# A change to a kernel

A Trainium2 kernel in raw Bass. Each change is traced through the code before it is run; then its result is given, and at the end why.

## The inputs

From the reference program:

~~~python
D_MODEL = 1024
BATCH = 1
SEQ = 256
DEPTH = 2
N_META = 16
HEAD_DIM = 64
A_Q_HEADS = D_MODEL // HEAD_DIM
A_KV_HEADS = A_Q_HEADS // 4
IDX_HEADS = 8
IDX_DIM = 64
B_HEADS = D_MODEL // HEAD_DIM
D_FF = 4 * D_MODEL
BLOCK = 128
TOPK_MAX = 256
ROPE_THETA = 10000.0
EPS = 1e-6
N_A = DEPTH // 2
N_B = DEPTH - N_A
A_Q_W = A_Q_HEADS * HEAD_DIM
A_KV_W = A_KV_HEADS * HEAD_DIM
IDX_Q_W = IDX_HEADS * IDX_DIM
A_SPLITS = (A_Q_W, A_Q_W + A_KV_W, A_Q_W + 2 * A_KV_W,
            A_Q_W + 2 * A_KV_W + IDX_Q_W, A_Q_W + 2 * A_KV_W + IDX_Q_W + IDX_DIM)
A_IN_W = A_SPLITS[-1] + IDX_HEADS
B_W = B_HEADS * HEAD_DIM
KV_IN_W = 2 * B_W + B_HEADS
N_MIXERS = 2
N_CONV_LAYERS = (DEPTH + N_MIXERS - 1) // N_MIXERS
N_ATTN_LAYERS = DEPTH // N_MIXERS
CONV_WIDTH = 3
ATT_HEADS = 8
ATT_HEAD_DIM = D_MODEL // (2 * ATT_HEADS)
Q_BLOCK = 128
PEER_HEADS = 8
PEER_KEYS = 128
PEER_N_EXPERTS = PEER_KEYS * PEER_KEYS
PEER_TOPK = 16
PEER_QK_DIM = 256
PEER_HALF = PEER_QK_DIM // 2
def setup_inputs(seed=0):
    out = dict(first_inputs(seed))
    for name, value in second_inputs(seed + 1).items():
        if name != "x":
            out[name + "_2"] = value
    return out
def setup_inputs(seed=0):
    import zlib
    import numpy as np
    out = dict(_drawn_inputs(seed))
    spreads = {}
    factors = {'a_q_gain': 8.0,
     'a_k_gain': 8.0,
     'kv_norm': 6.09,
     'kv_k_gain': 8.0,
     'b_q_gain': 8.0,
     'attn_subln_g_2': 23.29}
    for name, (base, spread) in spreads.items():
        noise = np.random.default_rng([zlib.crc32(name.encode()), seed]).standard_normal(out[name].shape)
        drawn = base * np.exp(spread * noise) if base else spread * noise
        out[name] = __import__('jax').numpy.asarray(drawn.astype(out[name].dtype))
    for name, factor in factors.items():
        out[name] = (out[name] * factor).astype(out[name].dtype)
    return out
~~~

## The kernel

This version passes the check below. Parts that the changes do not touch are left out, as marked.

~~~python
import math
from contextlib import ExitStack
import numpy as np
import concourse.bass as bass
from concourse import mybir
F32 = mybir.dt.float32
F32R = mybir.dt.float32r
U32 = mybir.dt.uint32
ALU = mybir.AluOpType
ACT = mybir.ActivationFunctionType
AX = mybir.AxisListType
P = 128
D = 1024
KC = D // P
SEQ = 256
N_META = 16
T = SEQ + N_META
FF = 4 * D
HD = 64
HEADS = 16
TILE_N = 512
CPT = TILE_N // P
EPS = 1e-6
LN_EPS = 1e-5
NEG = -1.0e30
GONE = -3.0e38
TOPK = 64
# ... lines 28 to 39 left out
assert sum(sum(a) for a in AFTER_HEAD) == EARLY and EARLY % RING == 0
ROWS = [(0, N_META), (N_META, P), (N_META + P, P)]
G_KI, G_QI, G_KV, G_Q = 0, 1, 2, 3
G_AOUT = 5
G_W1 = [7, 32]
G_W2 = [15, 40]
G_F, G_BK, G_BV, G_BQ, G_BOUT = 23, 24, 26, 28, 30
G_CONV, G_COUT = 48, 54
G_QKV, G_WO = 60, 66
G_PQ = [56, 68]
N_TILES = 72
VEC = {}
def _vec_layout():
    at = 0
# ... lines 54 to 59 left out
N_VEC = _vec_layout()
TAB = {}
def _tab_layout():
    at = 0
# ... lines 64 to 69 left out
def build(nc, xT_in, w_stream, ada_w, tab_in, vec_in, alibi_in, subkeys, experts, lam_in, subln_in, out):
    ctx = ExitStack()
    with ctx:
        def sb(name, shape, dt=F32):
            return ctx.enter_context(nc.sbuf_tensor(name, shape, dt))
        def sem(name):
            return ctx.enter_context(nc.semaphore(name))
        def twin(name, shape, at):
            return nc.alloc_sbuf_tensor_at(name, shape, F32R, offset=at)
        at = -(-nc.sbuf_base // 32) * 32
        wring = sb("wring", [P, 2, KC, TILE_N])
        wlo = twin("wlo", [P, 2, KC, TILE_N], at)
        xT = sb("xT", [P, KC, T])
        whi = sb("whi", [P, KC, TILE_N], F32R)
        at = -(-nc.sbuf_base // 32) * 32
        hT = sb("hT", [P, KC, T])
        hTl = twin("hTl", [P, KC, T], at)
        hTh = sb("hTh", [P, KC, T], F32R)
        tab = sb("tab", [P, N_TAB])
        vec = sb("vec", [P, N_VEC])
# ... lines 90 to 95 stand in the diff
        arena_at = -(-nc.sbuf_base // 32) * 32
        arena = sb("arena", [P, ARENA])
        banks = [ctx.enter_context(nc.psum_tensor(f"bank{i}", [P, TILE_N], F32)) for i in range(8)]
# ... lines 99 to 114 left out
        def arena_twin(name, shape, start):
            return twin(name, shape, arena_at + 4 * start)
# ... lines 117 to 121 left out
        sqT = first(KC, T)
# ... lines 123 to 131 left out
        kA = m(2, T)
        vA = m(3, 256)
# ... lines 134 to 143 stand in the diff
        sq_pair = m(2, 2, T)
        m = carve(ATT)
        att_oB = carve(ATT)(3, D)
        kvl = arena_twin("kvl", [P, KC, T], m.at[0])
        kvT = m(KC, T)
        m = carve(ATT + 3 * D)
# ... lines 150 to 155 stand in the diff
        att_sm = m(4, T)
        att_p = m(4, T)
# ... lines 158 to 162 left out
        kvh = arena_twin("kvh", [P, KC, T], m.at[0])
# ... lines 164 to 166 left out
        fz = m(4, T)
# ... lines 168 to 196 left out
        xnT = m(KC, SEQ)
        sq2T = m(KC, SEQ)
        gbT = m(KC, SEQ)
        gcT = m(KC, SEQ)
        zT = m(KC, SEQ + 2)
        zcl = arena_twin("zcl", [P, KC, SEQ], m.at[0])
        zcT = m(KC, SEQ)
        zch = arena_twin("zch", [P, KC, SEQ], 4 * KC * SEQ)
# ... lines 205 to 209 left out
        hf = carve(3 * KC * SEQ)(KC, SEQ)
# ... lines 211 to 235 left out
        def table(name):
            at, n = TAB[name]
            return tab[:, at:at + n]
        def vcol(name, i=0, n=1):
            at, _ = VEC[name]
            return vec[:, at + i:at + i + n]
# ... lines 242 to 248 stand in the diff
        hi_done, lo_done = sem("hi_done"), sem("lo_done")
        hn_hi, hn_split, kv_hi, kv_split = sem("hn_hi"), sem("hn_split"), sem("kv_hi"), sem("kv_split")
        ot_split, h1_hi, h1_split = sem("ot_split"), sem("h1_hi"), sem("h1_split")
        mod_hi, mod_split, zc_hi, zc_split = sem("mod_hi"), sem("mod_split"), sem("zc_hi"), sem("zc_split")
        lin_done = sem("lin_done")
        sq_ready, ss_ready, rt_ready, hn_ready = sem("sq_ready"), sem("ss_ready"), sem("rt_ready"), sem("hn_ready")
        res_done = sem("res_done")
        dve_seq, act_seq, pool_seq = sem("dve_seq"), sem("act_seq"), sem("pool_seq")
# ... lines 257 to 263 stand in the diff
        relu_done, h1_done = sem("relu_done"), sem("h1_done")
        fz_done, fln_done, c_ready = sem("fz_done"), sem("fln_done"), sem("c_ready")
        ada_landed = [sem(f"ada_landed{s}") for s in range(2)]
        silu_done, ada_summed, ada_red, ada_ready = sem("silu_done"), sem("ada_summed"), sem("ada_red"), sem("ada_ready")
        mod_ready, xa_ready = sem("mod_ready"), sem("xa_ready")
        conv_copied, conv_z, conv_ready = sem("conv_copied"), sem("conv_z"), sem("conv_ready")
        xn_ready, mean_done, xc_done, sq2_done, var_done, rt2_done, ln_done = (
            sem("xn_ready"), sem("mean_done"), sem("xc_done"), sem("sq2_done"), sem("var_done"), sem("rt2_done"),
            sem("ln_done"))
# ... lines 273 to 280 left out
        d_qk, d_v, d_s, d_smd, d_nm, d_exp, d_ad, d_ptd, d_ptc, d_pvd, d_oc, d_sqd, d_ssd, d_rtd, d_on = (
            sem("d_qk"), sem("d_v"), sem("d_s"), sem("d_smd"), sem("d_nm"), sem("d_exp"), sem("d_ad"), sem("d_ptd"),
# ... lines 283 to 285 left out
        out_done = sem("out_done")
        items_a = [(r, i) for r in range(3) for i in range(HEADS)]
        items_b = [(r, i) for r in (1, 2) for i in range(HEADS)]
        items_all = [(0, n, r, i) for n, (r, i) in enumerate(items_a)] + [(1, n, r, i) for n, (r, i) in enumerate(items_b)]
        items_d = [(r, h) for r in range(2) for h in range(A_HEADS)]
        def head_of(layer, i):
            return (i % 4) * 4 + i // 4 if layer == 0 else i
# ... lines 293 to 304 stand in the diff
                    sp.dma_start(wring[:, s], w_stream[2 * p + s]).then_inc(w_landed[s], 16)
            sp.wait_ge(ln_done, 4 * KC)
            sp.dma_start(out, x2).then_inc(out_done, 16)
# ... lines 308 to 313 stand in the diff
            def ada_chunk(b, p, s, load):
# ... lines 315 to 367 left out
        def _(pe):
            mm = nc.tensor.matmul
            def parts(hi, lo, n0, n1):
                return lambda kc: (hi[:, kc, n0:n1], lo[:, kc, n0:n1])
# ... lines 372 to 377 left out
            def chunk(g, c, dst, rhs, ready=None):
                pe.wait_ge(lo_done, CPT * g + c + 1)
                for kc in range(KC):
                    if ready:
                        ready(kc)
# ... lines 383 to 389 stand in the diff
                    last.then_inc(lin_done, inc)
            def after(sem_, n):
                return lambda kc: pe.wait_ge(sem_, n + kc + 1)
# ... lines 393 to 400 stand in the diff
                items = items_a if layer == 0 else items_b
                base = 0 if layer == 0 else len(items_a)
                tiles0 = 0 if layer == 0 else 3
                def scores(n):
                    r, i = items[n]
                    q0, nq = ROWS[r]
# ... lines 407 to 409 left out
                    bank = banks[2 + n % 4][0:nq, 0:w]
                    if layer == 0:
                        j, g = i // 4, slice(32 * (i % 4), 32 * (i % 4) + 32)
                        mm(bank, qA[g, 2 * j, q0:w], kA[g, 0, 0:w], start=True, stop=False)
                        mm(bank, qA[g, 2 * j + 1, q0:w], kA[g, 1, 0:w], start=False, stop=True).then_inc(s_done, 1)
# ... lines 415 to 423 stand in the diff
                    pe.wait_ge(exp_done, base + n + 1)
                    if n >= 2 or layer:
                        pe.wait_ge(pt_copied, base + n - 1)
                    for kt in range(r + 1):
                        k0, nk = ROWS[kt]
                        last = nc.tensor.transpose(banks[6 + n % 2][0:nk, kt * P:kt * P + nq],
                                                   att_p[0:nq, n % 4, k0:k0 + nk], ident[0:nq, 0:nq])
                    last.then_inc(pt_done, 1)
                def values(n):
                    r, i = items[n]
                    q0, nq = ROWS[r]
# ... lines 435 to 468 left out
            def mlp(layer, n0):
# ... lines 470 to 488 left out
                for j in range(2):
                    for kb in range(4):
# ... lines 491 to 493 left out
                        for c in range(CPT):
# ... lines 495 to 499 left out
                            for kc in range(KC):
                                last = mm3(banks[c][:, 0:n], wparts(g, kc, c * P, (c + 1) * P),
                                           parts(h1h, h1l, 0, n)(kb * KC + kc), kb == 0 and kc == 0,
                                           kb == 3 and kc == KC - 1)
                            last.then_inc(lin_done, 1)
            def ada_reduce(b):
                pe.wait_ge(ada_summed, b + 1)
# ... lines 507 to 513 stand in the diff
            chunk(G_KI, 1, banks[1][:, 0:T], h_all)
            for r in (1, 2):
                q0, nq = ROWS[r]
# ... lines 517 to 586 left out
            def normed_chunks(g0, n0, w, rhs):
# ... lines 588 to 594 left out
                chunk_sums(n0 + 7)
            pe.wait_ge(fz_done, 1)
            normed_chunks(G_BK, 0, T, kv_all)
# ... lines 598 to 612 stand in the diff
            ada_reduce(2)
            norm_sums(3, N_META)
# ... lines 615 to 626 stand in the diff
                def slot(t, k, r):
                    base = SLOTS * (2 * layer + t)
                    pe.wait_ge(diag_ready, k * RING + (base + r + 1))
                    for b in range(2):
                        last = mm(banks[2 * t + b][:, :], diag[:, r], g_ring[:, r, D + b * TILE_N:D + (b + 1) * TILE_N],
                                  start=False, stop=False)
                    last.then_inc(slot_used[r], 1)
                def edges(t, start):
                    for b in range(2):
                        last = mm(banks[2 * t + b][:, :], table("zeros"), hrow[:, t, b * TILE_N:(b + 1) * TILE_N], start=start, stop=not start)
# ... lines 637 to 710 left out
            for x in range(4):
                for c in range(CPT):
                    if x:
                        pe.wait_ge(d_qk, 4 * (x - 1) + c + 1)
# ... lines 715 to 723 stand in the diff
                r, h = items_d[n]
# ... lines 725 to 776 left out
        def _(act):
            af = nc.scalar.activation
            seq = [0]
            def link(ins):
                seq[0] += 1
                ins.then_inc(act_seq, 1)
                act.wait_ge(act_seq, seq[0])
            def split_hi(g, c, free=0, p=0):
                if c == 0:
                    act.wait_ge(w_landed[g % 2], p * 16 + 16 * (g // 2 + 1))
                if g:
                    act.wait_ge(lin_done, p * (2 * CPT) + (CPT * (g - 1) + max(c + 1, free)))
                nc.scalar.copy(whi[:, :, c * P:(c + 1) * P], wring[:, g % 2, :, c * P:(c + 1) * P]).then_inc(hi_done, 1)
            def split_his(g, free=0):
                for c in range(CPT):
                    split_hi(g, c, free)
            def hi_parts(dst, src, n0, n1, ready, done, at):
# ... lines 794 to 803 stand in the diff
            def copy_turned(layer):
                n = 0 if layer == 0 else 6
                for r in ((0, 1, 2) if layer == 0 else (1, 2)):
                    q0, nq = ROWS[r]
                    for b in range(2):
                        act.wait_ge(ot_done, n + 1)
                        src = banks[6 + b][:, :].rearrange("p (c q) -> p c q", c=4)[:, :, 0:nq]
# ... lines 811 to 825 left out
            def relus(layer, n):
# ... lines 827 to 831 left out
                def two(p, s, wait):
                    for c in range(CPT):
# ... lines 834 to 836 left out
                        af(relu_buf[:, c, 0:n], banks[c][:, 0:n], ACT.Relu).then_inc(relu_done, 1)
# ... lines 838 to 842 left out
                with act.Fori(1, 4) as p:
# ... lines 844 to 856 stand in the diff
            nc.scalar.mul(wiA, banks[2][:, 0:16], IDX_HEADS ** -0.5 * HD ** -0.5).then_inc(wi_ready, 1)
            split_hi(1, 2, CPT)
            split_hi(1, 3, CPT)
            split_his(2)
            def pair_squares(n, g, b):
                act.wait_ge(lin_done, CPT * g + b + 1)
# ... lines 863 to 896 left out
            pair_root(4, T, 1.0 / HD, 0)
# ... lines 898 to 907 stand in the diff
            act.wait_ge(lin_done, CPT * G_F + CPT)
            split_his(G_BK, CPT)
            link(af(fz[0:16, 1], banks[0][0:16, 0:T], ACT.Abs, bias=vcol("f_bias")[0:16]))
            af(fz[0:16, 0], banks[0][0:16, 0:T], ACT.Identity, bias=vcol("f_bias")[0:16]).then_inc(fz_done, 1)
            link(af(fz[0:16, 2], fz[0:16, 1], ACT.Exp, scale=-1.0))
            af(fz[0:16, 2], fz[0:16, 2], ACT.Ln, bias=ones[0:16, 0:1]).then_inc(fln_done, 1)
            def chunk_square(n, g, c, w):
# ... lines 915 to 917 left out
                af(sq_k[:, n % 2, 0:w], banks[c][:, 0:w], ACT.Square).then_inc(pair_sq, 1)
            def chunk_roots(g0, n0, w, scale, eps):
                for x in range(8):
                    chunk_square(n0 + x, g0 + x // CPT, x % CPT, w)
                    split_hi(g0 + x // CPT + 1, x % CPT)
                    if x >= 1:
                        pair_root(5 + n0 + x - 1, w, scale, eps)
# ... lines 925 to 946 stand in the diff
                def gelu(t, k, r):
                    act.wait_ge(dot_done, k * RING + (SLOTS * (2 * layer + t) + r + 1))
                    af(gel8[:, r:r + 1], act8[:, r:r + 1], ACT.Gelu).then_inc(gelu_done, 1)
                def gate_exp(t, h0, h1, nth):
                    act.wait_ge(ts_shift, 3 * layer + nth)
                    af(ts_[:, t, h0:h1], ts_[:, t, h0:h1], ACT.Exp).then_inc(ts_exp, 1)
# ... lines 953 to 984 left out
                for t in range(2):
# ... lines 986 to 991 left out
                    for b in range(2):
                        nc.scalar.copy(frow[:, b * TILE_N:(b + 1) * TILE_N], banks[2 * t + b][:, :]).then_inc(f_copied, 1)
            hi_parts(hTh, hT, 0, SEQ, mod_ready, mod_hi, 0)
            for c in range(16):
                act.wait_ge(lin_done, CPT * G_CONV + c + 1)
                dst = gbT[:, c] if c < 8 else gcT[:, c - 8]
# ... lines 998 to 1013 stand in the diff
            act.wait_ge(lam_sum, 1)
            af(lexp, lsum, ACT.Exp).then_inc(lam_exp, 1)
            for c in range(16):
                act.wait_ge(lin_done, CPT * G_QKV + c + 1)
                dst = dq[:, c] if c < 8 else dk[:, c - 8]
# ... lines 1019 to 1028 stand in the diff
                if n < N:
                    r, h = items_d[n]
# ... lines 1031 to 1068 left out
        def _(dve):
            v = nc.vector
            seq = [0]
            def link(ins):
                seq[0] += 1
                ins.then_inc(dve_seq, 1)
                dve.wait_ge(dve_seq, seq[0])
            def mark(ins):
                seq[0] += 1
                ins.then_inc(dve_seq, 1)
            def settle():
                dve.wait_ge(dve_seq, seq[0])
            def split_lo(g, c, p=0):
                dve.wait_ge(hi_done, p * (2 * CPT) + (CPT * g + c + 1))
                cols = slice(c * P, (c + 1) * P)
                v.tensor_tensor(wlo[:, g % 2, :, cols], wring[:, g % 2, :, cols], whi[:, :, cols].bitcast(F32),
                                ALU.subtract).then_inc(lo_done, 1)
# ... lines 1086 to 1088 left out
            def lo_part(dst, src, hi, hi_sem, n, done):
                dve.wait_ge(hi_sem, n)
                v.tensor_tensor(dst, src, hi.bitcast(F32), ALU.subtract).then_inc(done, 1)
# ... lines 1092 to 1115 left out
            def residual(g0, n0, last_of_tile):
                for x in range(2):
                    for g in range(g0 + x * last_of_tile, g0 + (x + 1) * last_of_tile - 1):
                        split_los(g + 1)
                    for c in range(CPT):
                        g = g0 + x * last_of_tile + last_of_tile - 1
                        dve.wait_ge(lin_done, CPT * g + c + 1)
# ... lines 1123 to 1132 stand in the diff
                        w = q0 + nq
                        dve.wait_ge(s_done, base + n + 1)
# ... lines 1135 to 1137 left out
                        v.tensor_tensor_reduce(att_sm[0:nq, n % 4, 0:w], banks[2 + n % 4][0:nq, 0:w], bias, 1.0, -3.0e38,
                                               ALU.add, ALU.max, att_mx[0:nq, r, i:i + 1]).then_inc(sm_done, 1)
# ... lines 1140 to 1152 left out
                    if n >= 3:
# ... lines 1154 to 1156 left out
                        if i == HEADS - 1:
                            dve.wait_ge(pv_done, base + x + 1)
                            link(v.reciprocal(att_rs[0:nq, r], att_sum[0:nq, r]))
                            for b in range(2):
# ... lines 1161 to 1170 left out
                                ins = v.tensor_tensor(dst, src, inv, ALU.mult)
# ... lines 1172 to 1175 left out
            def squares(layer, n):
# ... lines 1177 to 1193 left out
                with dve.Fori(1, 4) as p:
                    two(p, 0, True)
# ... lines 1196 to 1202 stand in the diff
            rope(banks[0][:, 0:T], banks[1][:, 0:T], kiA[:, 0], kiA[:, 1], ki_roped)
            split_los(1)
            for j in range(2):
                dve.wait_ge(lin_done, CPT * G_QI + 2 * j + 2)
# ... lines 1207 to 1213 left out
            def ada_add(b):
                dve.wait_ge(ada_red, b + 1)
                link(v.tensor_tensor(adaM[:, b], banks[5][:, 0:24], vcol("ada_b", 24 * b, 24), ALU.add))
                v.tensor_scalar(adaM[:, b, 8:24], adaM[:, b, 8:24], 1.0, None, ALU.add).then_inc(ada_ready, 1)
# ... lines 1218 to 1228 left out
            for n in range(2 * IDX_HEADS):
# ... lines 1230 to 1233 left out
                    dve.wait_ge(logit_used, n)
                before = scoreA[:, r - 1, 0:w] if h else causal[:, T - w:T]
# ... lines 1236 to 1254 stand in the diff
                turned_lo(n, *ROWS[n // 2], n % 2)
            residual(G_AOUT, 0, 1)
            ada_add(0)
# ... lines 1258 to 1261 left out
            norm_scale(2, 0, [(kvT, kvh, kvl, "kv_norm", 0, kv_hi, kv_split, 0), (hT, hTh, hTl, "attn_norm", 8, hn_hi, hn_split, 16)])
            split_los(G_BK)
            dve.wait_ge(fz_done, 1)
# ... lines 1265 to 1271 stand in the diff
                    split_lo(g0 + x // CPT + 1, x % CPT)
                    dve.wait_ge(pair_rt, n + 1)
# ... lines 1274 to 1282 left out
            for n in range(4):
                turned_lo(6 + n, *ROWS[1 + n // 2], n % 2)
            residual(G_BOUT, N_META, 1)
            ada_add(2)
# ... lines 1287 to 1318 stand in the diff
                    dve.wait_ge(lin_done, CPT * g0 + k + 1)
                    v.scalar_tensor_tensor(xnT[:, k], banks[k % CPT][:, 0:SEQ], adaM[:, i, 16 + k:17 + k], xaT[:, k],
                                           ALU.mult, ALU.add).then_inc(xn_ready, 1)
# ... lines 1322 to 1356 left out
            def gate_shift(t, h0, h1):
                n = h1 - h0
                link(v.tensor_copy(gsum[:, 0:n], ts_[:, t, h0:h1, 0:1].rearrange("p h a -> p (h a)")))
                v.tensor_tensor(ts_[:, t, h0:h1], ts_[:, t, h0:h1], gsum[:, 0:n].unsqueeze(2).to_broadcast([P, n, PK]),
                                ALU.subtract).then_inc(ts_shift, 1)
            def gate_norm(layer, t, h0, h1, nth):
                n = h1 - h0
                dve.wait_ge(ts_exp, 3 * layer + nth)
                link(v.tensor_reduce(gsum[:, 0:n], ts_[:, t, h0:h1], AX.X, ALU.add))
                link(v.reciprocal(ginv[:, 0:n], gsum[:, 0:n]))
                link(v.tensor_tensor(gate[:, t, h0 * PK:h1 * PK].rearrange("p (h k) -> p h k", h=n), ts_[:, t, h0:h1],
# ... lines 1368 to 1374 stand in the diff
                                           act8[:, r:r + 1]).then_inc(dot_done, 1)
# ... lines 1376 to 1422 left out
                for t in range(2):
                    for k in range(KC):
                        dve.wait_ge(ft_done, 4 * layer + 2 * t + k // 4 + 1)
                        v.scalar_tensor_tensor(xnT[:, k, t * P:(t + 1) * P],
# ... lines 1427 to 1460 stand in the diff
            v.tensor_reduce(lsum, lprod, AX.X, ALU.add).then_inc(lam_sum, 1)
            link(v.tensor_scalar(sublns, subln, 1.0 - LAM_INIT, None, ALU.mult))
            dve.wait_ge(lam_exp, 1)
            link(v.tensor_tensor(lneg, lexp[:, 1:2], lexp[:, 0:1], ALU.subtract))
# ... lines 1465 to 1470 stand in the diff
                    r, h = items_d[n]
# ... lines 1472 to 1498 left out
            for r in range(2):
                dve.wait_ge(d_rtd, r + 1)
                link(v.reciprocal(d_ri[:, r], d_rt[:, r]))
                link(v.tensor_tensor(heads(d_o[:, r]), heads(d_o[:, r]),
                                     d_ri[:, r].unsqueeze(2).to_broadcast([P, A_HEADS, P]), ALU.mult))
                v.tensor_tensor(heads(d_o2[:, r]), heads(d_o[:, r]),
                                sublns.unsqueeze(1).to_broadcast([P, A_HEADS, P]), ALU.mult).then_inc(d_on, 1)
# ... lines 1506 to 1512 stand in the diff
    a = np.asarray(a).reshape(-1, KC, P)
# ... lines 1514 to 1518 left out
def _constants():
    tab = np.zeros((P, N_TAB), np.float32)
    def put(name, a):
        at, n = TAB[name]
        tab[:a.shape[0], at:at + n] = a
    part = np.arange(P)
# ... lines 1525 to 1539 left out
    alibi = np.stack([np.where(dist >= 0, -s * dist * np.float32(HD ** 0.5), NEG) for s in slopes], 1).astype(np.float32)
# ... lines 1541 to 1569 left out
    vec = np.zeros((P, N_VEC), f32)
    def put(name, a):
        at, n = VEC[name]
# ... lines 1573 to 1578 left out
    for name, src in (("gain_q", "a_q_gain"), ("gain_k", "a_k_gain")):
# ... lines 1580 to 1586 left out
    tab, alibi = _constants()
# ... lines 1588 to 1609 left out
~~~

## The check

Each version is built for the chip and then run in the instruction-level simulator with its race detector on. The run must end, and the outputs must be finite and agree with the reference within bounds. A version can fail by a data race, a semaphore race, a deadlock, NaN or inf, wrong values, a read of memory that it has not written, or a refusal by the build. The simulator fills memory that was never written with NaN and refuses most reads of bytes that still belong to an earlier tile.

## Change 1, to the kernel above

~~~diff
--- before.py
+++ after.py
@@ -90,6 +90,9 @@
         alibi = sb("alibi", [P, A_HEADS, SEQ])
         adaM = sb("adaM", [P, 4, 24])
         c_silu = sb("c_silu", [P, KC])
+        warm = sb("warm", [P, 1])
+        ident_r = sb("ident_r", [P, P], F32R)
+        negsel_r = sb("negsel_r", [P, 16], F32R)
         rt = sb("rt", [P, 2, T])
         rinv = sb("rinv", [P, 2, T])
         ARENA = 28 * 1024
@@ -134,10 +137,10 @@
         wiA = m(16)
         maskA = m(2, T)
         top8 = m(8)
+        scoreA = m(2, T)
         att_oA = carve(m.at[0])(3, D)
         qiA = m(4, T)
         kiA = m(2, T)
-        scoreA = m(2, T)
         reluA = m(2, T)
         rope_t = m(4, T)
         pairn = m(2, T)
@@ -150,6 +153,10 @@
         kB = m(8, T)
         qB = m(8, SEQ)
         cT = m(T)
+        cth = arena_twin("cth", [P, T], m.at[0])
+        m(T)
+        ctl = arena_twin("ctl", [P, T], m.at[0])
+        m(T)
         vB = m(3, D)
         att_o = [att_oA, att_oB]
         m = carve(m.at[0])
@@ -242,7 +249,7 @@
         ident, ones = table("ident"), table("ones")
         causal = table("causal")
         x2 = xT[:, :, N_META:T]
-        const_landed = sem("const_landed")
+        x_landed, const_landed, alibi_landed = sem("x_landed"), sem("const_landed"), sem("alibi_landed")
         lam_landed = sem("lam_landed")
         sk_landed = sem("sk_landed")
         w_landed = [sem(f"w_landed{s}") for s in range(2)]
@@ -257,7 +264,7 @@
         ki_roped, wi_ready, qi_roped, v_ready = sem("ki_roped"), sem("wi_ready"), sem("qi_roped"), sem("v_ready")
         pair_sq, pair_ss, pair_rt, pair_done = sem("pair_sq"), sem("pair_ss"), sem("pair_rt"), sem("pair_done")
         logit_done, logit_relu, logit_used = sem("logit_done"), sem("logit_relu"), sem("logit_used")
-        mask_ready = sem("mask_ready")
+        ident_ready = sem("ident_ready")
         s_done, sm_done, nmx_done, exp_done = sem("s_done"), sem("sm_done"), sem("nmx_done"), sem("exp_done")
         pt_done, pt_copied, pv_done = sem("pt_done"), sem("pt_copied"), sem("pv_done")
         o_copied, ot_done, ot_copied = sem("o_copied"), sem("ot_done"), sem("ot_copied")
@@ -293,12 +300,11 @@
         block = ctx.enter_context(nc.Block())
         @block.sync
         def _(sp):
-            sp.dma_start(xT[:, :, :], xT_in).then_inc(const_landed, 16)
+            sp.dma_start(xT[:, :, :], xT_in).then_inc(x_landed, 16)
+            sp.dma_start(vec[:, :], vec_in).then_inc(const_landed, 16)
             sp.dma_start(tab[:, :], tab_in).then_inc(const_landed, 16)
-            sp.dma_start(vec[:, :], vec_in).then_inc(const_landed, 16)
             for s in range(2):
                 sp.dma_start(wring[:, s], w_stream[s]).then_inc(w_landed[s], 16)
-            sp.dma_start(alibi[:, :, :], alibi_in).then_inc(const_landed, 16)
             with sp.Fori(1, N_TILES // 2) as p:
                 for s in range(2):
                     sp.wait_ge(lin_done, p * (2 * CPT) + (s - 1) * CPT)
@@ -308,6 +314,7 @@
             sp.wait_ge(out_done, 16)
         @block.gpsimd
         def _(pool):
+            pool.wait_ge(w_landed[1], 16)
             for s in range(2):
                 pool.dma_start(ada_ring[:, s], ada_w[s]).then_inc(ada_landed[s], 16)
             pool.wait_ge(silu_done, 1)
@@ -383,7 +390,7 @@
                     last = mm3(dst, wparts(g, kc, c * P, (c + 1) * P), rhs(kc), kc == 0, kc == KC - 1)
                 last.then_inc(lin_done, 1)
             def rows(g, c0, n, dst, lhs, inc):
-                pe.wait_ge(lo_done, CPT * g + CPT)
+                pe.wait_ge(lo_done, CPT * g + -(-(c0 + n) // P))
                 for kc in range(KC):
                     last = mm3(dst, lhs(kc), wparts(g, kc, c0, c0 + n), kc == 0, kc == KC - 1)
                 if inc:
@@ -393,8 +400,8 @@
             def norm_sums(i, n0):
                 if i:
                     pe.wait_ge(ada_ready, i)
-                pe.wait_ge(sq_ready, i + 1)
                 for kc in range(KC):
+                    pe.wait_ge(sq_ready, 8 * i + kc + 1)
                     last = mm(banks[4][:, 0:T - n0], ones[:, 0:P], sqT[:, kc, n0:T], start=kc == 0, stop=kc == KC - 1)
                 last.then_inc(ss_ready, 1)
             def attention(layer):
@@ -415,9 +422,11 @@
                     else:
                         g = slice(64 * (i % 2), 64 * (i % 2) + 64)
                         mm(bank, qB[g, i // 2, q0 - N_META:w - N_META], kB[g, i // 2, 0:w], start=True, stop=False)
-                        mm(bank, cT[0:16, q0:w], ident[0:16, i:i + 1].to_broadcast([16, w]), start=False, stop=False)
-                        mm(bank, table("negsel")[0:16, i:i + 1].to_broadcast([16, nq]), cT[0:16, 0:w], start=False,
-                           stop=True).then_inc(s_done, 1)
+                        for part in (cth, ctl):
+                            mm(bank, part[0:16, q0:w], ident_r[0:16, i:i + 1].to_broadcast([16, w]), start=False, stop=False)
+                            last = mm(bank, negsel_r[0:16, i:i + 1].to_broadcast([16, nq]), part[0:16, 0:w], start=False,
+                                      stop=part is ctl)
+                        last.then_inc(s_done, 1)
                 def turn(n):
                     r, i = items[n]
                     q0, nq = ROWS[r]
@@ -507,7 +516,7 @@
                 for n in range(24):
                     last = mm(banks[5][:, n:n + 1], ada_acc[:, n], ones[:, 0:1], start=True, stop=True)
                 last.then_inc(ada_red, 1)
-            pe.wait_ge(const_landed, 64)
+            pe.wait_ge(const_landed, 32)
             norm_sums(0, 0)
             h_all = parts(hTh, hTl, 0, T)
             chunk(G_KI, 0, banks[0][:, 0:T], h_all, after(hn_split, 0))
@@ -598,15 +607,19 @@
             pe.wait_ge(pair_done, 5 + 8)
             for x in range(2):
                 g = G_BV + x
-                for r, (q0, nq) in enumerate(ROWS):
-                    if x:
-                        pe.wait_ge(v_ready, 3 + r + 1)
-                    rows(g, 0, TILE_N, banks[r][0:nq, :], parts(kvh, kvl, q0, q0 + nq), (1, 1, 2)[r])
+                for half in range(2):
+                    c0 = half * TILE_N // 2
+                    for r, (q0, nq) in enumerate(ROWS):
+                        if x and half == 0:
+                            pe.wait_ge(v_ready, 3 + r + 1)
+                        rows(g, c0, TILE_N // 2, banks[r][0:nq, c0:c0 + TILE_N // 2], parts(kvh, kvl, q0, q0 + nq),
+                             ((0, 0, 2), (1, 0, 1))[half][r])
             pe.wait_ge(v_ready, 9)
             pe.wait_ge(hn_split, 24)
             normed_chunks(G_BQ, 8, SEQ, parts(hTh, hTl, N_META, T))
             pe.wait_ge(pair_done, 5 + 16)
             pe.wait_ge(c_ready, 1)
+            pe.wait_ge(ident_ready, 2)
             attention(1)
             pe.wait_ge(ot_split, 10)
             out_proj(G_BOUT, SEQ, parts(hTh, hTl, N_META, T), 16)
@@ -615,12 +628,14 @@
             mlp(1, N_META)
             ada_reduce(3)
             def layer_norm(i):
-                pe.wait_ge(xn_ready, (8, 24, 32, 48)[i])
+                if i == 0:
+                    pe.wait_ge(ada_ready, 4)
                 for kc in range(KC):
+                    pe.wait_ge(xn_ready, (0, 16, 24, 40)[i] + kc + 1)
                     last = mm(banks[4][:, 0:SEQ], table("ones_mean"), xnT[:, kc], start=kc == 0, stop=kc == KC - 1)
                 last.then_inc(mean_done, 1)
-                pe.wait_ge(sq2_done, i + 1)
                 for kc in range(KC):
+                    pe.wait_ge(sq2_done, 8 * i + kc + 1)
                     last = mm(banks[5][:, 0:SEQ], table("ones_mean"), sq2T[:, kc], start=kc == 0, stop=kc == KC - 1)
                 last.then_inc(var_done, 1)
             def peer_layer(layer):
@@ -715,9 +730,12 @@
                     chunk(G_QKV + x, c, banks[c][:, 0:SEQ], h2, after(mod_split, 16) if x == 0 and c == 0 else None)
             for x in range(2):
                 g = G_QKV + 4 + x
-                for t in range(2):
-                    pe.wait_ge(d_qk, 12 + 2 * x + t + 1)
-                    rows(g, 0, TILE_N, banks[2 * x + t][:, :], parts(hTh, hTl, t * P, (t + 1) * P), 2)
+                for half in range(2):
+                    c0 = half * TILE_N // 2
+                    for t in range(2):
+                        pe.wait_ge(d_qk, 12 + 2 * x + t + 1)
+                        rows(g, c0, TILE_N // 2, banks[2 * x + t][:, c0:c0 + TILE_N // 2], parts(hTh, hTl, t * P, (t + 1) * P),
+                             ((0, 2), (1, 1))[half][t])
             pe.wait_ge(d_qk, 16)
             pe.wait_ge(d_v, 4)
             def d_scores(n):
@@ -794,10 +812,18 @@
                 for kc in range(KC):
                     act.wait_ge(ready, at + kc + 1)
                     nc.scalar.copy(dst[:, kc, n0:n1], src[:, kc, n0:n1]).then_inc(done, 1)
+            def norm_squares(i, n0, chunks):
+                for kc in chunks:
+                    if i:
+                        act.wait_ge(res_done, 8 * (i - 1) + kc + 1)
+                    af(sqT[:, kc, n0:T], xT[:, kc, n0:T], ACT.Square).then_inc(sq_ready, 1)
+            def last_tile(g, i, n0):
+                norm_squares(i, n0, range(CPT))
+                for c in range(CPT):
+                    norm_squares(i, n0, [CPT + c])
+                    split_hi(g + 1, c)
             def norm_root(i, n0):
-                if i:
-                    act.wait_ge(res_done, 8 * i)
-                af(sqT[:, :, n0:T], xT[:, :, n0:T], ACT.Square).then_inc(sq_ready, 1)
+                af(warm[:, :], vcol("eps", 0), ACT.Sqrt)
                 act.wait_ge(ss_ready, i + 1)
                 af(rt[:, 0, 0:T - n0], banks[4][:, 0:T - n0], ACT.Sqrt, scale=1.0 / D,
                    bias=vcol("eps", 0)).then_inc(rt_ready, 1)
@@ -844,13 +870,17 @@
                     two(p, 0, True)
                     two(p, 1, True)
                 hidden_hi(0, 31)
-                for g in range(G_W2[layer], G_W2[layer] + 8):
+                for g in range(G_W2[layer], G_W2[layer] + 7):
                     split_his(g + 1)
-            act.wait_ge(const_landed, 64)
-            af(c_silu[:, :], vcol("c", 0, KC), ACT.Silu).then_inc(silu_done, 1)
+            act.wait_ge(x_landed, 16)
+            norm_squares(0, 0, range(KC))
+            act.wait_ge(const_landed, 32)
+            nc.scalar.copy(ident_r[:, :], ident).then_inc(ident_ready, 1)
+            nc.scalar.copy(negsel_r[:, :], table("negsel")).then_inc(ident_ready, 1)
             split_his(0)
             norm_root(0, 0)
             hi_parts(hTh, hT, 0, T, hn_ready, hn_hi, 0)
+            af(c_silu[:, :], vcol("c", 0, KC), ACT.Silu).then_inc(silu_done, 1)
             split_hi(1, 0)
             split_hi(1, 1)
             act.wait_ge(lin_done, CPT * G_KI + 4)
@@ -898,10 +928,11 @@
             attention(0)
             copy_turned(0)
             split_his(G_AOUT + 1)
-            split_his(G_AOUT + 2)
+            last_tile(G_AOUT + 1, 1, 0)
             norm_root(1, 0)
             hi_parts(hTh, hT, 0, T, hn_ready, hn_hi, 8)
             relus(0, T)
+            last_tile(G_W2[0] + 7, 2, 0)
             norm_root(2, 0)
             hi_parts(kvh, kvT, 0, T, hn_ready, kv_hi, 16)
             hi_parts(hTh, hT, 0, T, hn_ready, hn_hi, 24)
@@ -925,22 +956,29 @@
                 pair_root(5 + n0 + 7, w, scale, eps)
             chunk_roots(G_BK, 0, T, 1.0 / HD, 0)
             for x in range(2):
+                split_hi(G_BV + x + 1, 0, 2)
+                split_hi(G_BV + x + 1, 1, 2)
                 for r, (q0, nq) in enumerate(ROWS):
-                    act.wait_ge(lin_done, CPT * (G_BV + x) + (1, 2, 4)[r])
-                    if r == 2:
-                        split_his(G_BV + x + 1, CPT)
+                    act.wait_ge(lin_done, CPT * (G_BV + x) + (3, 4, 4)[r])
+                    if r == 1:
+                        split_hi(G_BV + x + 1, 2, CPT)
+                        split_hi(G_BV + x + 1, 3, CPT)
                     nc.scalar.copy(vB[0:nq, r, x * TILE_N:(x + 1) * TILE_N], banks[r][0:nq, :]).then_inc(v_ready, 1)
             chunk_roots(G_BQ, 8, SEQ, 1.0, 1)
             attention(1)
             copy_turned(1)
             split_his(G_BOUT + 1)
-            split_his(G_BOUT + 2)
+            last_tile(G_BOUT + 1, 3, N_META)
             norm_root(3, N_META)
             hi_parts(hTh, hT, N_META, T, hn_ready, hn_hi, 32)
             relus(1, SEQ)
+            split_his(G_W2[1] + 8)
+            act.dma_start(alibi[:, :, :], alibi_in).then_inc(alibi_landed, 16)
             def layer_norm(i):
-                act.wait_ge(xc_done, i + 1)
-                af(sq2T[:, :, :], xnT[:, :, :], ACT.Square).then_inc(sq2_done, 1)
+                for kc in range(KC):
+                    act.wait_ge(xc_done, 8 * i + kc + 1)
+                    af(sq2T[:, kc], xnT[:, kc], ACT.Square).then_inc(sq2_done, 1)
+                af(warm[:, :], vcol("eps", 0), ACT.Sqrt)
                 act.wait_ge(var_done, i + 1)
                 af(rt[:, 0, 0:SEQ], banks[5][:, 0:SEQ], ACT.Sqrt, bias=vcol("eps", 2)).then_inc(rt2_done, 1)
             def peer_layer(layer):
@@ -998,16 +1036,18 @@
                 nc.scalar.copy(dst, banks[c % CPT][:, 0:SEQ]).then_inc(conv_copied, 1)
                 split_hi(G_CONV + c // CPT + 1, c % CPT)
             split_his(G_CONV + 5)
-            split_his(G_CONV + 6)
-            act.wait_ge(conv_z, 8)
-            hi_parts(zch, zcT, 0, SEQ, conv_ready, zc_hi, 0)
+            for kc in range(KC):
+                if kc < CPT:
+                    split_hi(G_CONV + 6, kc)
+                act.wait_ge(conv_ready, kc + 1)
+                nc.scalar.copy(zch[:, kc], zcT[:, kc]).then_inc(zc_hi, 1)
             split_his(G_COUT + 1)
             split_his(G_COUT + 2)
             layer_norm(0)
             act.dma_start(skT, subkeys[0]).then_inc(sk_landed, 16)
             peer_layer(0)
             layer_norm(1)
-            act.wait_ge(ln_done, 16)
+            act.wait_ge(ln_done, 9)
             act.dma_start(lam4, lam_in).then_inc(lam_landed, 16)
             act.dma_start(subln, subln_in).then_inc(lam_landed, 16)
             hi_parts(hTh, hT, 0, SEQ, mod_ready, mod_hi, 16)
@@ -1019,10 +1059,13 @@
                 nc.scalar.copy(dst, banks[c % CPT][:, 0:SEQ]).then_inc(d_qk, 1)
                 split_hi(G_QKV + c // CPT + 1, c % CPT)
             for x in range(2):
+                split_hi(G_QKV + 5 + x, 0, 2)
+                split_hi(G_QKV + 5 + x, 1, 2)
                 for t in range(2):
-                    act.wait_ge(lin_done, CPT * (G_QKV + 4 + x) + 2 * t + 2)
+                    act.wait_ge(lin_done, CPT * (G_QKV + 4 + x) + t + 3)
                     if t:
-                        split_his(G_QKV + 5 + x, CPT)
+                        split_hi(G_QKV + 5 + x, 2, CPT)
+                        split_hi(G_QKV + 5 + x, 3, CPT)
                     nc.scalar.copy(dv[:, t, x * TILE_N:(x + 1) * TILE_N], banks[2 * x + t][:, :]).then_inc(d_v, 1)
             N = len(items_d)
             for n in range(N + 2):
@@ -1123,10 +1166,20 @@
                         k = CPT * x + c
                         v.tensor_tensor(xT[:, k, n0:T], banks[c][:, 0:T - n0], xT[:, k, n0:T], ALU.add).then_inc(res_done, 1)
                         split_lo(g + 1, c)
+            def select_keys(r):
+                w = sum(ROWS[r])
+                s = scoreA[:, r - 1, 0:w]
+                for _ in range(TOPK // 8):
+                    link(v.max(top8, s))
+                    link(v.match_replace(s, top8, s, GONE))
+                link(v.tensor_scalar(maskA[:, r - 1, 0:w], s, GONE / 2, NEG, ALU.is_gt, ALU.mult))
+                link(v.tensor_tensor(maskA[:, r - 1, 0:w], maskA[:, r - 1, 0:w], causal[:, T - w:T], ALU.add))
             def attention(layer):
                 items = items_a if layer == 0 else items_b
                 base = 0 if layer == 0 else len(items_a)
                 for n in range(len(items) + 3):
+                    if layer == 0 and n == HEADS + 8:
+                        select_keys(2)
                     if n < len(items):
                         r, i = items[n]
                         q0, nq = ROWS[r]
@@ -1196,7 +1249,8 @@
                     two(p, 1, True)
                 hidden_lo(0, 30)
                 hidden_lo(0, 31)
-            dve.wait_ge(const_landed, 64)
+            dve.wait_ge(x_landed, 16)
+            dve.wait_ge(const_landed, 32)
             split_los(0)
             norm_scale(0, 0, [(hT, hTh, hTl, "attn_norm", 0, hn_hi, hn_split, 0)])
             dve.wait_ge(lin_done, CPT * G_KI + 2)
@@ -1236,19 +1290,13 @@
                 v.scalar_tensor_tensor(scoreA[:, r - 1, 0:w], reluA[:, n % 2, 0:w], wiA[:, 8 * (r - 1) + h:8 * (r - 1) + h + 1],
                                        before, ALU.mult, ALU.add).then_inc(logit_used, 1)
             dve.wait_ge(logit_used, 2 * IDX_HEADS)
-            for r in (1, 2):
-                w = sum(ROWS[r])
-                s = scoreA[:, r - 1, 0:w]
-                for _ in range(TOPK // 8):
-                    link(v.max(top8, s))
-                    link(v.match_replace(s, top8, s, GONE))
-                link(v.tensor_scalar(maskA[:, r - 1, 0:w], s, GONE / 2, NEG, ALU.is_gt, ALU.mult))
-                link(v.tensor_tensor(maskA[:, r - 1, 0:w], maskA[:, r - 1, 0:w], causal[:, T - w:T], ALU.add))
             for n in range(1, 5):
                 pair_norm(n, 2 * ((n - 1) % 2), "gain_q", qA[:, 2 * n - 2], qA[:, 2 * n - 1])
                 if n < 3:
                     split_lo(4, 2 * n - 2)
                     split_lo(4, 2 * n - 1)
+                if n == 2:
+                    select_keys(1)
             split_los(5)
             attention(0)
             for n in range(6):
@@ -1265,7 +1313,9 @@
             link(v.tensor_scalar(fz[0:16, 3], fz[0:16, 0], 0.0, None, ALU.min))
             dve.wait_ge(fln_done, 1)
             link(v.tensor_tensor(fz[0:16, 3], fz[0:16, 3], fz[0:16, 2], ALU.subtract))
-            v.tensor_tensor_scan(cT[0:16], ones[0:16, 0:T], fz[0:16, 3], 0.0, ALU.mult, ALU.add).then_inc(c_ready, 1)
+            link(v.tensor_tensor_scan(cT[0:16], ones[0:16, 0:T], fz[0:16, 3], 0.0, ALU.mult, ALU.add))
+            link(v.tensor_copy(cth[0:16], cT[0:16]))
+            v.tensor_tensor(ctl[0:16], cT[0:16], cth[0:16].bitcast(F32), ALU.subtract).then_inc(c_ready, 1)
             def chunk_norms(g0, n0, w, gain, dst):
                 for x in range(8):
                     n = 5 + n0 + x
@@ -1287,32 +1337,36 @@
             norm_scale(3, N_META, [(hT, hTh, hTl, "mlp_norm", 8, hn_hi, hn_split, 24)])
             squares(1, SEQ)
             residual(G_W2[1], N_META, 4)
-            ada_add(3)
-            dve.wait_ge(ada_ready, 4)
-            dve.wait_ge(res_done, 32)
-            def modulate(i, dst):
-                for c in range(KC + 2):
-                    if c < KC:
-                        v.tensor_scalar(dst[:, c, 0:SEQ], x2[:, c], adaM[:, i, 8 + c:9 + c], adaM[:, i, c:c + 1], ALU.mult,
-                                        ALU.add).then_inc(mod_ready, 1)
-                    if c >= 2:
-                        k = c - 2
-                        lo_part(hTl[:, k, 0:SEQ], dst[:, k, 0:SEQ], hTh[:, k, 0:SEQ], mod_hi, 8 * i + k + 1, mod_split)
-            def layer_norm(i):
+            dve.wait_ge(ada_ready, 3)
+            def modulate_chunk(i, dst, c):
+                v.tensor_scalar(dst[:, c, 0:SEQ], x2[:, c], adaM[:, i, 8 + c:9 + c], adaM[:, i, c:c + 1], ALU.mult,
+                                ALU.add).then_inc(mod_ready, 1)
+            def modulate_lo(i, dst, c):
+                lo_part(hTl[:, c, 0:SEQ], dst[:, c, 0:SEQ], hTh[:, c, 0:SEQ], mod_hi, 8 * i + c + 1, mod_split)
+            def layer_norm(i, dst=None):
                 dve.wait_ge(xn_ready, (8, 24, 32, 48)[i])
                 dve.wait_ge(mean_done, i + 1)
-                mean = banks[4][:, 0:SEQ].unsqueeze(1).to_broadcast([P, KC, SEQ])
-                v.tensor_tensor(xnT, xnT, mean, ALU.subtract).then_inc(xc_done, 1)
+                for c in range(KC):
+                    v.tensor_tensor(xnT[:, c], xnT[:, c], banks[4][:, 0:SEQ], ALU.subtract).then_inc(xc_done, 1)
                 dve.wait_ge(rt2_done, i + 1)
                 link(v.reciprocal(rinv[:, 0, 0:SEQ], rt[:, 0, 0:SEQ]))
-                dve.wait_ge(xc_done, i + 1)
-                for c in range(KC):
-                    mark(v.scalar_tensor_tensor(xnT[:, c], xnT[:, c], vcol("ln_g", 8 * i + c), rinv[:, 0, 0:SEQ], ALU.mult,
-                                                ALU.mult))
-                settle()
-                for c in range(KC):
-                    v.tensor_scalar(x2[:, c], xnT[:, c], vcol("ln_b", 8 * i + c), None, ALU.add).then_inc(ln_done, 1)
-                dve.wait_ge(ln_done, 8 * i + 8)
+                dve.wait_ge(xc_done, 8 * i + 8)
+                scaled = []
+                for n in range(KC + 4):
+                    if n < KC:
+                        mark(v.scalar_tensor_tensor(xnT[:, n], xnT[:, n], vcol("ln_g", 8 * i + n), rinv[:, 0, 0:SEQ], ALU.mult,
+                                                    ALU.mult))
+                        scaled.append(seq[0])
+                    if 1 <= n < KC + 1:
+                        c = n - 1
+                        dve.wait_ge(dve_seq, scaled[c])
+                        v.tensor_scalar(x2[:, c], xnT[:, c], vcol("ln_b", 8 * i + c), None, ALU.add).then_inc(ln_done, 1)
+                    if 2 <= n < KC + 2:
+                        dve.wait_ge(ln_done, 8 * i + n - 1)
+                        if dst is not None:
+                            modulate_chunk(i + 1, dst, n - 2)
+                    if n >= 4 and dst is not None:
+                        modulate_lo(i + 1, dst, n - 4)
             def mixer_residual(i, g0, n_before):
                 link(v.tensor_scalar(xaT, x2, ALPHA, None, ALU.mult))
                 for k in range(KC):
@@ -1368,7 +1422,6 @@
                                      ginv[:, 0:n].unsqueeze(2).to_broadcast([P, n, PK]), ALU.mult))
             def peer_layer(layer):
                 i = 2 * layer + 1
-                modulate(i, hf)
                 def dot(t, k, r):
                     dve.wait_ge(g_landed[r], k * 16 + (16 * (SLOTS // RING * (2 * layer + t)) + 16))
                     v.tensor_tensor_reduce(g_ring[:, r, 0:D], g_ring[:, r, 0:D], hrow[:, t], 1.0, 0.0, ALU.mult, ALU.add,
@@ -1427,34 +1480,47 @@
                                                banks[4 + 2 * t + k // 4][:, (k % 4) * P:(k % 4 + 1) * P],
                                                adaM[:, i, 16 + k:17 + k], xa2[:, k, t * P:(t + 1) * P], ALU.mult,
                                                ALU.add).then_inc(xn_ready, 1)
-            modulate(0, hT)
+            for n in range(KC + 2):
+                if n < KC:
+                    dve.wait_ge(res_done, 24 + n + 1)
+                    modulate_chunk(0, hT, n)
+                if n >= 2:
+                    modulate_lo(0, hT, n - 2)
+            ada_add(3)
+            dve.wait_ge(ada_ready, 4)
             link(v.memset(zT[:, :, 0:2], 0.0))
             for g in range(G_CONV + 1, G_CONV + 5):
                 split_los(g)
-            for c in range(KC):
-                dve.wait_ge(lin_done, CPT * G_CONV + 16 + c + 1)
-                dve.wait_ge(conv_copied, 16)
-                v.tensor_tensor(zT[:, c, 2:SEQ + 2], banks[c % CPT][:, 0:SEQ], gcT[:, c], ALU.mult).then_inc(conv_z, 1)
-                split_lo(G_CONV + 5 + c // CPT, c % CPT)
-            dve.wait_ge(conv_z, 8)
-            for c in range(KC):
-                mark(v.tensor_scalar(zcT[:, c], zT[:, c, 0:SEQ], vcol("conv_w", c), None, ALU.mult))
-            for tap in (1, 2):
-                settle()
-                for c in range(KC):
-                    mark(v.scalar_tensor_tensor(zcT[:, c], zT[:, c, tap:tap + SEQ], vcol("conv_w", 8 * tap + c), zcT[:, c],
-                                                ALU.mult, ALU.add))
-            settle()
-            for c in range(KC + 2):
-                if c < KC:
+            dve.wait_ge(conv_copied, 16)
+            tap_done = {}
+            for n in range(KC + 6):
+                if n < KC:
+                    dve.wait_ge(lin_done, CPT * G_CONV + 16 + n + 1)
+                    v.tensor_tensor(zT[:, n, 2:SEQ + 2], banks[n % CPT][:, 0:SEQ], gcT[:, n], ALU.mult).then_inc(conv_z, 1)
+                    split_lo(G_CONV + 5 + n // CPT, n % CPT)
+                for tap in range(3):
+                    c = n - 1 - tap
+                    if not 0 <= c < KC:
+                        continue
+                    src, w = zT[:, c, tap:tap + SEQ], vcol("conv_w", 8 * tap + c)
+                    if tap == 0:
+                        dve.wait_ge(conv_z, c + 1)
+                        mark(v.tensor_scalar(zcT[:, c], src, w, None, ALU.mult))
+                    else:
+                        dve.wait_ge(dve_seq, tap_done[c])
+                        mark(v.scalar_tensor_tensor(zcT[:, c], src, w, zcT[:, c], ALU.mult, ALU.add))
+                    tap_done[c] = seq[0]
+                c = n - 4
+                if 0 <= c < KC:
+                    dve.wait_ge(dve_seq, tap_done[c])
                     v.tensor_tensor(zcT[:, c], zcT[:, c], gbT[:, c], ALU.mult).then_inc(conv_ready, 1)
-                if c >= 2:
-                    lo_part(zcl[:, c - 2], zcT[:, c - 2], zch[:, c - 2], zc_hi, c - 1, zc_split)
+                c = n - 6
+                if 0 <= c < KC:
+                    lo_part(zcl[:, c], zcT[:, c], zch[:, c], zc_hi, c + 1, zc_split)
             mixer_residual(0, G_COUT, 0)
-            layer_norm(0)
+            layer_norm(0, hf)
             peer_layer(0)
-            layer_norm(1)
-            modulate(2, hT)
+            layer_norm(1, hT)
             dve.wait_ge(lam_landed, 32)
             link(v.tensor_tensor(lprod, lam4.rearrange("p (a b) d -> p a b d", b=2)[:, :, 0],
                                  lam4.rearrange("p (a b) d -> p a b d", b=2)[:, :, 1], ALU.mult))
@@ -1465,6 +1531,7 @@
             link(v.tensor_scalar(lneg, lneg, -LAM_INIT, None, ALU.add))
             for g in range(G_QKV + 1, G_WO + 1):
                 split_los(g)
+            dve.wait_ge(alibi_landed, 16)
             N = len(items_d)
             for n in range(N + 2):
                 if n < N:
@@ -1506,7 +1573,7 @@
             for n in range(4):
                 turned_lo(10 + n, n // 2 * P, P, n % 2)
             mixer_residual(2, G_WO, 0)
-            layer_norm(2)
+            layer_norm(2, hf)
             peer_layer(1)
             layer_norm(3)
 def _chunked(a):
~~~

### Trace

1. The diff in order.
 - New SBUF `warm`, `ident_r`, `negsel_r`.
 - `scoreA` moves ahead of `att_oA`; `cth`, `ctl` are added after `cT`.
 - `x_landed` and `alibi_landed` split from `const_landed`; `mask_ready` becomes `ident_ready`. The alibi load moves to the ACT queue.
 - Pool waits on `w_landed[1]`.
 - `rows` waits per chunk; the BV and QKV value tiles run in halves.
 - `sq_ready`, `xc_done`, `sq2_done` become per-chunk; `last_tile` interleaves squares with splits.
 - The layer-1 bias uses F32R parts.
 - `select_keys` is split in two.
 - `modulate`, `layer_norm` and the conv become pipelines; `ln_done` 16 becomes 9.

2. Loads. `const_landed` now has two 16-increments and its waiters ask for 32, so both must land. `xT` is first touched by ACT after `x_landed` 16; DVE waits for it as well, and PE reaches it only through `sq_ready`. In pool's `wait_ge(w_landed[1], 16)`, the second load into slot 1 needs `lin_done` 8, and therefore the first load. The value is unambiguous.

3. Does `scoreA` survive until `select_keys(2)`? The call is at n = 24 in attention, after `att_oA` writes may start. `att_oA = carve(m.at[0])` now begins after `scoreA`, so they are disjoint. `maskA[:, 1]` is first needed at n = 32 (r = 2) and `maskA[:, 0]` at n = 16. Both selections end in `link`. The temporaries under `att_oA` (`qiA`, `kiA`, `reluA`, `rope_t`) are finished with once the logits and pair norms are done.

4. F32R bias. `cth` is written by `tensor_copy`, linked; `ctl` gets the remainder and then `c_ready`. `ident_r` and `negsel_r` are ACT copies made after `const_landed` 32, and PE waits `ident_ready` 2. Each bank group is one start, then four F32R products, with stop on `ctl`. Both operands of each product are F32R, partitions 0:16. The selector entries, if 0 and ±1, lose nothing, and high plus remainder restores `cT`. The arena twins reserve their own `m(T)`.

5. BV halves. Increments are (0,0,2),(1,0,1), total 4. After half 0 the count is 2, so ACT splits chunks 0 and 1 with `free` = 2. Bank 0 is complete at 3, bank 1 before 4, bank 2 at 4; the waits (3,4,4) match. PE re-enters bank r at x = 1 after `v_ready` 3+r+1. The second half's start=True clears bits, not data, as the Trainium skill's PSUM page says, and nothing accumulates into the first half afterwards. QKV: (0,2),(1,1), waits t+3: the same arithmetic holds.

6. Squares. For i = 1, `last_tile(G_AOUT+1)` squares k = 0..3 at `res_done` 1..4, then 4+c followed by `split_hi(g+1, c)`. DVE does residual 4+c, then `split_lo(g+1, c)`, which waits for that split; ACT's square needs only the residual. No cycle. i = 2 waits 9..16 and i = 3 waits 17..24, matching the residual order. The W2 loop is one shorter: layer 0 regains tile 8 in `last_tile`, layer 1 in `split_his(G_W2[1]+8)`, which is 48. Could `sqT` lie under buffers that W2 still reads? Those carve lines are left out, so it cannot be settled.

7. `warm` is written repeatedly by ACT and read by nobody. The Trainium skill calls ScalarE's queue strict FIFO, and successive `warm` writes have semaphore round trips between them.

8. Modulate 0. `ada_ready` 3 covers `adaM[:, 0]`. Chunk n needs `res_done` 24+n+1. `modulate_lo` n−2 waits on `mod_hi`; ACT reaches `hi_parts` after splitting tile 48, which needs only W2 to finish. `ada_add(3)` comes later, and PE's `layer_norm(0)` waits `ada_ready` 4 before bank 5 is reused.

9. Layer norm, PE side. `xn_ready` bases are 0, 16, 24, 40. For i = 1 the total reaches 24 with t = 1 giving 17..24, so base 16 needs both halves of chunk kc. PE may write bank 4 at 17; DVE's reads of banks 4 and 5 (t = 0) were counts 9..16, done. `xc_done` and `sq2_done` use 8i+kc+1 on both sides.

10. Layer norm, DVE side. n = 1 scales through `scaled[0]`; `ln_done` 8i+n−1 is exactly chunk n−2. The first `modulate_lo` is at n = 4, when `ln_done` has reached 8i+4. For i = 1 ACT waits `ln_done` 9, then runs `hi_parts` from `mod_ready` 17, issued at n = 2. So `mod_hi` 17 arrives; the old value 16 would have blocked, and 9 does not. For i = 0 and 2, ACT proceeds to `peer_layer`, whose opening lines are partly left out. The early `lam4` and `subln` loads can overlap DVE still reading `xnT`; where those buffers lie is not printed.

11. Conv pipeline. Conv pipeline aside, `zch` starts at 4·2048 = 8192, exactly where `gcT` starts. Could ACT's early `zch[kc]` overwrite live `gcT`? `zch[kc]` covers offsets 256kc to 256kc+256; `gcT[c]` starts at 256c. Chunk kc+1 starts at 256kc+256, at the end. So only chunk kc is touched. At kc = 0: 0..256 against `gcT[1]` from 256. At kc = 7: 1792..2048 touches `gcT[7]`. `conv_ready` kc+1 follows `tap_done[kc]`, the third tap, so those reads are complete.

12. Conv ordering. Tap 0 of c runs at n = c+1 after `conv_z` c+1; taps 1 and 2 wait on the previous mark. At n = 4 DVE's `split_lo(G_CONV+6, 0)` needs ACT's `split_hi`, which ACT issues before waiting `conv_ready` 1. At n = 6 the `zc_hi` 1 wait is met by ACT's first copy. The last trip, n = 13, needs `zc_hi` 8, produced from `conv_ready` 8 at n = 11. No cycle. `zcl` replaces `zcT` chunk by chunk after that copy.

13. Alibi lands on its own semaphore and DVE waits 16 before the last attention. New fixed SBUF is about 0.6 KiB; arena growth is 544 floats inside a fixed arena.

14. Forecast: the riskiest new access is ACT's `zch[kc]` over `zT`, closed by `act.wait_ge(conv_ready, kc + 1)` with the 256 against 258 pitch. The unprinted placements of `sqT` and `lam4` leave a residual chance of a data race. No printed line produces a failure, so a pass is expected.

Verdict before the run: it passes the check (chance of passing: 72 in 100).

### Result

The version passed the check.

## Why change 1 passed

A near version deadlocked:

~~~text
DeadlockException: Deadlock detected!
simulate(): machine quiescent with 52 timeline(s) still parked — deadlock:
  core 0 I-12249: parked on SemWait { wait: SyncWait { sync_type: semaphore, id: 173, ant_name: Some("ln_done"), wait_mode: sem_ge_imm, wait_value: Some(16), wait_reg: None }, receive_overhead_ns: 4 }
  core 0 I-16490: parked on SemWait { wait: SyncWait { sync_type: semaphore, id: 116, ant_name: Some("mod_hi"), wait_mode: sem_ge_imm, wait_value: Some(17), wait_reg: None }, receive_overhead_ns: 7 }
[cut]
~~~

From that version to this one:

~~~diff
--- before.py
+++ after.py
@@ -1048,5 +1048,5 @@
             peer_layer(0)
             layer_norm(1)
-            act.wait_ge(ln_done, 16)
+            act.wait_ge(ln_done, 9)
             act.dma_start(lam4, lam_in).then_inc(lam_landed, 16)
             act.dma_start(subln, subln_in).then_inc(lam_landed, 16)
~~~

The tightest spot is the second norm, `layer_norm(1, hT)`. On DVE, trip n adds chunk n-1 to `ln_done`, modulates chunk n-2, and from n = 4 runs `modulate_lo(i + 1, dst, n - 4)`. The first of these waits for `mod_hi` 8·2+0+1 = 17, when only 8+4 = 12 `ln_done` increments have been issued.

ACT supplies `mod_hi` 17 from `hi_parts(hTh, hT, 0, SEQ, mod_ready, mod_hi, 16)`, which stands after its wait on `ln_done`. `act.wait_ge(ln_done, 9)` is met by trip n = 1. ACT then needs `mod_ready` 17, issued at n = 2, and 24, issued at n = 9; DVE's last low part comes at n = 11. No cycle remains.

The near version differs in that one line and waited for 16. Its message shows I-12249 parked on `ln_done` 16 and I-16490 on `mod_hi` 17, likely the ACT and DVE sides. Increments 13 to 16 lie behind DVE's wait, and `mod_hi` 17 behind ACT's.

The rule comes from the code and the message: a wait must not ask for a count that its own later increment is needed to reach.

On a chip. No chip run of this version is shown, and a pass in the simulator leaves that open.

The trace in hindsight. Step 10 decided it: it found that 16 would have blocked and 9 does not, which the near run confirms. Step 14 ranked `zch` over `zT` as the riskiest access (it lies over `gcT`, as step 11 has it), while the near run shows the `ln_done` wait breaking.

Another slip, in step 10: "n = 1 scales through `scaled[0]`". Chunk 0 is scaled at n = 0; trip n = 1 waits for that mark and adds `ln_b`.

The pass settles, for the simulator, the doubts over `sqT` in step 6 and over `lam4` and `subln` in step 10. Those placements rest on left-out lines, as does the carve start behind step 11's 8192. The other `ln_done`, `mod_ready` and `mod_hi` counts hold on recount.

To carry over. When a consumer loop is merged into the loop that raises a semaphore, recount each other engine's wait on it against the increments issued before the merged loop's first wait on that engine.
